# A change to a kernel

A Trainium2 kernel in raw Bass. Each change is traced through the code before it is run; then its result is given, and at the end why.

## The inputs

From the reference program:

~~~python
D_MODEL = 2048
BATCH = 1
SEQ = 512
DEPTH = 1
NSA_HEADS = 16
NSA_GROUPS = 4
NSA_HPG = NSA_HEADS // NSA_GROUPS
NSA_DIM = 64
NSA_WIDTH = NSA_HEADS * NSA_DIM
KV_WIDTH = NSA_GROUPS * NSA_DIM
N_KV_STREAMS = 6
CMP_BLOCK = 32
CMP_STRIDE = 16
CMP_HIDDEN = 256
SEL_BLOCK = 64
SEL_TOPK = 16
WINDOW = 512
QUERY_BLOCK = 128
SGU_GROUPS = 8
SGU_GROUP_DIM = 128
SGU_WIDTH = SGU_GROUPS * SGU_GROUP_DIM
SGU_CHUNK = 128
N_BRANCHES = 2
MEM_TOKENS = 256
MEM_HEADS = 4
MEM_DIM = 128
MEM_WIDTH = MEM_HEADS * MEM_DIM
FFN_HIDDEN = (8 * D_MODEL + 3 * 256 - 1) // (3 * 256) * 256
NORM_EPS = 1e-6
MASK_VALUE = -1e30
FORCED_SCORE = 1e6
IN_SPLITS = (NSA_WIDTH, N_KV_STREAMS * KV_WIDTH, NSA_HEADS * 3, SGU_WIDTH, SGU_WIDTH, N_BRANCHES * D_MODEL)
IN_WIDTH = sum(IN_SPLITS)
kernel_name = "hybrid_nsa_sgu_gated_block"
~~~

The reference program's inputs, by name, type and shape:

~~~text
x: float32 [1, 512, 2048]
mem: float32 [1, 256, 2048]
norm_mix_g: float32 [1, 2048]
w_in: float32 [1, 2048, 8752]
cmp_pe_k: float32 [1, 32, 64]
cmp_k_w1: float32 [1, 2048, 256]
cmp_k_b1: float32 [1, 256]
cmp_k_w2: float32 [1, 256, 64]
cmp_pe_v: float32 [1, 32, 64]
cmp_v_w1: float32 [1, 2048, 256]
cmp_v_b1: float32 [1, 256]
cmp_v_w2: float32 [1, 256, 64]
sgu_ln_g: float32 [1, 1024]
sgu_ln_b: float32 [1, 1024]
sgu_ws: float32 [1, 8, 128, 128]
sgu_b: float32 [1, 8, 128]
w_proj_a: float32 [1, 1024, 2048]
w_proj_b: float32 [1, 1024, 2048]
w_mix_out: float32 [1, 2048, 2048]
norm_cross_g: float32 [1, 2048]
norm_mem_g: float32 [1, 2048]
w_mq: float32 [1, 2048, 512]
w_mkv: float32 [1, 2048, 1024]
w_mo: float32 [1, 512, 2048]
norm_ffn_g: float32 [1, 2048]
w_ffn_in: float32 [1, 2048, 11264]
w_ffn_out: float32 [1, 5632, 2048]
norm_final_g: float32 [2048]
~~~

## The kernel

This version passes the check below. Parts that the changes do not touch are left out, as marked.

~~~python
import concourse.bass as bass
from concourse import mybir
from contextlib import ExitStack
F32 = mybir.dt.float32
F32R = mybir.dt.float32r
BF16 = mybir.dt.bfloat16
ACT = mybir.ActivationFunctionType
ALU = mybir.AluOpType
AX = mybir.AxisListType
P = 128
T = 512
TC = T // P
D = 2048
DK = D // P
MEM = 256
MC = MEM // P
HEADS, GROUPS, HD = 16, 4, 64
# ... lines 18 to 21 left out
SG = 8
MH = 4
# ... lines 24 to 28 left out
KIB = 1024
# ... lines 30 to 35 left out
class Phase:
    def __init__(self, prev, panels, quarters=4, groups=1, dmas=1):
# ... lines 38 to 54 left out
    def group(self, i, u):
        return self.group0 + self.ng * (2 * i + u)
    def at(self, p):
        return p // 2, p % 2
# ... lines 59 to 72 left out
    at, left, spent = [], list(range(tiles)), 0
    for step, cost in enumerate(costs):
# ... lines 75 to 84 left out
    ph, prev = {}, None
# ... lines 86 to 95 left out
def build(nc, x, mem, norm_mix_g, w_in, cmp_pe_k, cmp_k_w1, cmp_k_b1, cmp_k_w2, cmp_pe_v, cmp_v_w1,
# ... lines 97 to 99 left out
    PH = plan()
    ds = bass.ds
    with ExitStack() as ctx:
        def sem(name):
            return ctx.enter_context(nc.semaphore(name))
        base = (nc.sbuf_base + 63) // 64 * 64
        A = base + 32 * KIB
        B = A + 64 * KIB
        B2 = B + 32 * KIB
        C = B + 64 * KIB
        K = C + 40 * KIB
        def at(name, shape, dt, offset):
            return nc.alloc_sbuf_tensor_at(name, shape, dt, offset=offset)
# ... lines 113 to 115 left out
        act_hi = at("act_hi", [P, DK, T], F32R, A)
        act_lo = at("act_lo", [P, DK, T], F32R, A + 32 * KIB)
        x_rows = at("x_rows", [P, TC, D], F32, B)
        junk = at("junk", [P, D], F32, B2)
        small_rows = at("small_rows", [116, P], F32, C)
        kv_src = at("kv_src", [P, 2, GROUPS, T], F32, B2)
# ... lines 122 to 127 stand in the diff
        v_kv = at("v_kv", [P, 2, TC, 256], F32, C + 16 * KIB)
        k_t = at("k_t", [HD, 2, GROUPS, T], F32, C + 24 * KIB)
        qs = at("qs", [HD, HPG, T], F32, B)
# ... lines 131 to 133 left out
        o_parts = at("o_parts", [P, 2, 2, 3, HD], F32, B + 24 * KIB)
# ... lines 135 to 137 left out
        ws_rows = at("ws_rows", [P, SG, P], F32, B)
# ... lines 139 to 147 left out
        ws_t = at("ws_t", [P, SG, P], F32, C + 32 * KIB)
        rows_bc = at("rows_bc", [P, 2, 3, P], F32, C + 36 * KIB)
        gate_in = at("gate_in", [P, 2, 2, T], F32, C)
# ... lines 151 to 153 left out
        mem_rows = at("mem_rows", [P, MC, D], F32, C + 20 * KIB)
        x_cols = at("x_cols", [P, 2, TC, P], F32, C + 36 * KIB)
        mem_cols = at("mem_cols", [P, 2, MC, P], F32, C + 8 * KIB)
        xt = at("xt", [P, DK, T], F32, B)
        sq = at("sq", [P, 2, T], F32, C)
        sumsq = at("sumsq", [P, T], F32, C + 4 * KIB)
        rms_bc = at("rms_bc", [P, T], F32, C + 6 * KIB)
# ... lines 161 to 176 left out
        gated = at("gated", [P, T], F32, C + 32 * KIB)
# ... lines 178 to 183 left out
        spot = [K]
        def const(name, shape, dt=F32):
            size = mybir.dt.size(dt)
            for n in shape[1:]:
                size *= n
            t = at(name, shape, dt, spot[0])
            spot[0] += (size + 31) // 32 * 32
            return t
        ident = const("ident", [P, P])
# ... lines 193 to 196 left out
        valid = const("valid", [P, 1])
        eps = const("eps", [P, 1])
        cols = const("cols", [P, 116])
        ss = const("ss", [P, TC])
        rstd = const("rstd", [P, TC])
        bn = const("bn", [P, TC, 2, 6])
        mv_stat = const("mv_stat", [P, TC, 2])
        ln_rstd = const("ln_rstd", [P, TC])
        ln_shift = const("ln_shift", [P, TC])
        gates = const("gates", [P, TC, 48])
# ... lines 207 to 213 stand in the diff
        assert spot[0] <= nc.sbuf_usable_end, spot[0]
        G_MIX, G_CROSS, G_MEM, G_FFN, G_FINAL, PE_K, PE_V, B1_K, B1_V = 0, 16, 32, 48, 64, 80, 96, 112, 114
        bank = [ctx.enter_context(nc.psum_tensor(f"bank{b}", [P, T], F32)) for b in range(8)]
        merge_dram = nc.dram_tensor("merge_gates", [2 * DK * P, T], F32, kind="Internal").ap()
        raw_landed = [sem("raw_landed0"), sem("raw_landed1")]
# ... lines 219 to 221 left out
        banks_read = sem("banks_read")
# ... lines 223 to 239 left out
        ws_masked = sem("ws_masked")
        ws_turned = sem("ws_turned")
        ws_ready = sem("ws_ready")
# ... lines 243 to 257 left out
        kv_turned = sem("kv_turned")
        kv_rows_done = sem("kv_rows_done")
# ... lines 260 to 271 left out
        gates_open = sem("gates_open")
# ... lines 273 to 286 left out
        gates_landed = [sem("gates_landed0"), sem("gates_landed1")]
# ... lines 288 to 291 left out
        mem_landed = sem("mem_landed")
# ... lines 293 to 304 left out
        norm_inv = sem("norm_inv")
        xg_done = sem("xg_done")
        xg_hi = sem("xg_hi")
        xg_lo = sem("xg_lo")
        mvt_turned = sem("mvt_turned")
        mv_ready = sem("mv_ready")
# ... lines 311 to 317 left out
        m_pv = sem("m_pv")
        mo_hi_done = sem("mo_hi_done")
# ... lines 320 to 326 stand in the diff
        y_done = sem("y_done")
        y_turned = sem("y_turned")
# ... lines 329 to 331 left out
        def wait(eng, s, value):
            if not isinstance(value, int) or value > 0:
                eng.wait_ge(s, value)
        def runs(eng, n, body, peel=False):
            if peel:
                body(0)
            if n - peel > 0:
                with eng.Fori(1 if peel else 0, n) as i:
                    body(i)
# ... lines 341 to 346 left out
        GATE_TILES = 8 * DK
        HEAD_START = 3 * 3 * T
# ... lines 349 to 356 stand in the diff
        wo_v = w_mix_out[0].rearrange("(k p) n -> p k n", p=P)
        mq_v = w_mq[0].rearrange("(k p) n -> p k n", p=P)
# ... lines 359 to 365 left out
        def _(sp):
            def panel(ph, i, u, parts):
                s = ph.slot(u)
                wait(sp, split_done, ph.quarter(i, u) - ph.nq)
                for k0, k1, src in parts:
                    sp.dma_start(raw[:, s, k0:k1, 0:src.shape[2]], src).then_inc(raw_landed[s], 16)
# ... lines 372 to 376 left out
            for c in range(0, TC, 2):
                sp.dma_start(x_rows[:, c], x_v[:, c]).then_inc(x_landed[c], 16)
            columns(PH["c"], w_in_v, C_KV, peel=True)
            sp.wait_ge(turned, DK)
            for s, w in enumerate((cmp_k_w1, cmp_v_w1)):
                sp.dma_start(w1[s][:], w[0].rearrange("(k p) n -> p k n", p=P)).then_inc(w1_landed, 16)
# ... lines 383 to 389 left out
            ph = PH["ab"]
            def ab(i):
# ... lines 392 to 405 stand in the diff
                for u in range(2):
                    n = i * 2 + u
                    panel(ph, i, u, [(0, 16, wo_v[:, :, ds(n * P, P)])])
                    wait(sp, quarters_done, ph.quarter(i, u) - ph.nq)
                    sp.dma_start(x_cols[:, u], x_v[:, :, ds(n * P, P)]).then_inc(xcol_landed[u], 16)
            runs(sp, ph.n // 2, wo, peel=True)
            columns(PH["mk"], mkv_v, 0)
# ... lines 413 to 415 left out
            def mo(i):
                for u in range(2):
                    panel(ph, i, u, [(4 * j, 4 * j + 4, mo_v[:, :, ds((i * 2 + u) * 512 + j * P, P)]) for j in range(4)])
# ... lines 419 to 428 left out
            for c in range(TC):
                sp.wait_ge(y_done, c + 1)
                sp.dma_start(out_v[:, c], y_rows[:, c]).then_inc(stored, 16)
            sp.wait_ge(stored, 16 * TC)
        @block.tensor
        def _(pe):
# ... lines 435 to 446 left out
            def group(ph, i, u, hi, lo, n=T, m=P, extra=None, ready=None):
                g = ph.group(i, u)
                b = (ph.group0 + u) % 2
                wait(pe, banks_read, g - 1)
                dst = bank[b][0:m, 0:n]
                for q in range(ph.nq):
                    if extra and q == ph.nq - 1:
                        extra(dst)
                    if ready:
                        pe.wait_ge(ready[0], ready[1] + 4 * q + 4)
                    quarter(ph, i, u, q, dst, hi, lo, q == 0, q == ph.nq - 1, 4 * q, m)
# ... lines 458 to 495 left out
            for g in range(GROUPS):
                for hh in range(2):
                    mm = pe.matmul(bank[3][0:NCMP, g * HD:(g + 1) * HD], hid_t[1][:, hh, g * NCMP:(g + 1) * NCMP],
                                   w2[:, 1, hh], start=hh == 0, stop=hh == 1)
            mm.then_inc(cmp_out, 1)
            ph = PH["v"]
            pe.wait_ge(cmp_ready, 2)
            def kv_values(i):
# ... lines 504 to 517 stand in the diff
                mm = pe.transpose(bank[2][:, c * 48:(c + 1) * 48], gate_t[:, c * P:(c + 1) * P], ident[0:48, 0:48])
            mm.then_inc(kv_turned, 1)
            pe.wait_ge(gates_done, 1)
            ph = PH["merge"]
            def attention(j):
                n0 = j * ITEMS
                def gate_tiles(tiles):
                    for k in tiles:
                        p, t = divmod(k, DK)
                        if t == 0:
                            pe.wait_ge(banks_read, j * 8 + ph.group0 + p - 1)
# ... lines 529 to 533 left out
                for step in range(STEPS):
                    tiles = TILES_AT[step]
# ... lines 536 to 572 left out
                    if 0 <= step - PV_LAG < ITEMS:
# ... lines 574 to 582 left out
                        else:
                            for kj in range(qi + 1):
                                mm = pe.matmul(o, prob_t[:, t % 3, kj], v_kv[:, b - 1, kj, ds(j * HD, HD)], start=kj == 0, stop=kj == qi)
                        mm.then_inc(pv_done, 1)
                    if step >= OT_LAG and (step - OT_LAG) % 6 == 0:
                        unit = (step - OT_LAG) // 6
                        qi = unit % TC
                        pe.wait_ge(o_summed, j * UNITS + unit + 1)
                        if unit >= 2:
# ... lines 592 to 601 stand in the diff
                wait(pe, v_rows_done, n - 1)
                for c in range(TC):
                    mm = pe.transpose(bank[2 + u][:, c * P:(c + 1) * P], sv_t[:, u, c * P:(c + 1) * P], ident[:])
                mm.then_inc(v_turned, 1)
            def sgu_v(i):
                for u in range(2):
# ... lines 608 to 614 stand in the diff
            def mix(n, u):
                pe.wait_ge(vn_done, n + 1)
                wait(pe, mix_copied, n - 1)
                if isinstance(n, int) and n < 2:
                    pe.wait_ge(v_rows_done, SG)
                for c in range(TC):
                    mm = pe.matmul(bank[2 + u][:, c * P:(c + 1) * P], vn[:, u, c], ws_t[:, ds(n, 1), :],
# ... lines 622 to 632 left out
            def ab(i):
                for u in range(2):
                    for a, (h, l) in enumerate(((oa_hi, oa_lo), (ob_hi, ob_lo))):
                        wait(pe, banks_read, ph.group(i, u) + a - 1)
                        dst = bank[(ph.group0 + a) % 2][:]
# ... lines 638 to 643 left out
            def wo(i):
                for u in range(2):
# ... lines 646 to 649 left out
                    group(ph, i, u, hi16, lo16, extra=residual,
                          ready=(merge_lo_done, 0) if isinstance(i, int) and u == 0 else None)
# ... lines 652 to 654 left out
                    for c in range(MC):
                        mm = pe.transpose(bank[2 + u][:, c * P:(c + 1) * P], mem_cols[:, u, c], ident[:])
                    mm.then_inc(mem_turned, 1)
            runs(pe, ph.n // 2, wo, peel=True)
# ... lines 659 to 672 stand in the diff
                    group(ph, i, u, hm_h, hm_l, n=MEM)
                    pe.wait_ge(banks_read, ph.group(i, u) + 1)
                    wait(pe, mv_ready, i * 2 + u - 1)
                    for c in range(MC):
# ... lines 677 to 684 stand in the diff
                    h, q = divmod(step, 4)
# ... lines 686 to 691 stand in the diff
                    h, qi = divmod(t, TC)
                    if qi == 0:
# ... lines 694 to 709 stand in the diff
                    for c in range(MC):
                        mm = pe.matmul(bank[6 + h % 2][:, qi * P:(qi + 1) * P], mv_rows[:, c, h * P:(h + 1) * P],
                                       m_prob_t[:, t % 3, c], start=c == 0, stop=c == MC - 1)
                    mm.then_inc(m_pv, 1)
            pe.wait_ge(mo_lo_done, MH)
            ph = PH["mo"]
            def mo(i):
                for u in range(2):
                    for j in range(4):
# ... lines 719 to 725 stand in the diff
                for t in range(TC):
                    mm = pe.transpose(bank[2 + u][:, t * P:(t + 1) * P], x_out[:, u, t * P:(t + 1) * P], ident[:])
                mm.then_inc(y_turned, 1)
            tiles = 0
            for c, nk in enumerate(FFN_CHUNKS):
                ph = PH[f"f{c}"]
# ... lines 732 to 737 stand in the diff
                last = c == len(FFN_CHUNKS) - 1
                def fo(i):
                    for u in range(2):
                        group(ph, i, u, lambda k: ff_hi[:, k], lambda k: ff_lo[:, k],
                              ready=(ff_lo_done, tiles - nk) if isinstance(i, int) and u == 0 else None)
                        if last and not (isinstance(i, int) and i == 0 and u == 0):
                            turn_out(i * 2 + u - 1, 1 - u)
                runs(pe, ph.n // 2, fo, peel=True)
# ... lines 746 to 751 left out
        def _(dve):
            def split(ph, i, u, width=P, quarters=None):
                s = ph.slot(u)
                for q in quarters or range(ph.nq):
                    if q == 0:
                        dve.wait_ge(raw_landed[s], ph.landed(i, u))
                    n = ph.quarter(i, u) + q
                    wait(dve, quarters_done, n - ph.nq + 1)
                    src = raw[:, s, 4 * q:4 * q + 4, 0:width]
                    dve.tensor_copy(w_hi[:, q, :, 0:width], src).then_inc(hi_done, 1)
                    dve.wait_ge(hi_done, n + 1)
                    dve.tensor_tensor(w_lo[:, q, :, 0:width], src, w_hi[:, q, :, 0:width].bitcast(F32), ALU.subtract).then_inc(split_done, 1)
            def split_all(ph, start=0, peel=False):
                def body(i):
                    for u in range(2):
                        split(ph, i, u)
                if start == 0:
                    runs(dve, ph.n // 2, body, peel)
                else:
                    with dve.Fori(start, ph.n // 2) as i:
                        body(i)
# ... lines 773 to 860 left out
            dve.scalar_tensor_tensor(out=ln_shift[:], in0=mv_stat[:, :, 0], scalar=-1.0, in1=ln_rstd[:],
                                     op0=ALU.mult, op1=ALU.mult).then_inc(ln_ready, 1)
# ... lines 863 to 868 left out
            def mem_low(n, u):
                dve.wait_ge(mem_hi, n + 1)
                dve.scalar_tensor_tensor(out=hm_lo[:, ds(n, 1), :], in0=bank[2 + u][:, 0:MEM],
                                         scalar=cols[:, ds(n + G_MEM, 1)], in1=hm_hi[:, ds(n, 1), :].bitcast(F32),
                                         op0=ALU.mult, op1=ALU.subtract).then_inc(mem_lo, 1)
# ... lines 874 to 878 left out
            runs(dve, ph.n // 2, wo, peel=True)
            def inverse(n, buf):
                dve.wait_ge(norm_root, n + 1)
                dve.reciprocal(buf[:], buf[:]).then_inc(norm_inv, 1)
                dve.wait_ge(norm_inv, n + 1)
            def normed(k, done, gain):
                wait(dve, xg_hi, done + k - 1)
                wait(dve, xg_lo, done + k - 1)
                dve.scalar_tensor_tensor(out=xg[:, k % 2], in0=xt[:, k], scalar=cols[:, gain + k:gain + k + 1],
# ... lines 888 to 907 stand in the diff
                    dve.wait_ge(m_qk, t + 1)
                    wait(dve, m_exp, t - 3)
                    dve.tensor_reduce(neg_max[:, t % 4:t % 4 + 1], bank[2 + t % 2][:, 0:MEM], AX.X, ALU.max, negate=True).then_inc(m_max, 1)
                    dve.wait_ge(m_exp, t + 1)
                    dve.reciprocal(coef[:, 0, t % 3:t % 3 + 1], den[:, 0, t % 3:t % 3 + 1]).then_inc(m_inv, 1)
# ... lines 913 to 924 stand in the diff
                    dve.tensor_tensor(mo_lo[:, h], bank[6 + h % 2][:], mo_hi[:, h].bitcast(F32), ALU.subtract).then_inc(mo_lo_done, 1)
# ... lines 926 to 938 stand in the diff
            dve.wait_ge(norm_root, 3)
            dve.reciprocal(rstd[:], ss[:]).then_inc(rstd_done, 1)
# ... lines 941 to 943 left out
            for c in range(TC):
                dve.scalar_tensor_tensor(out=y_rows[:, c], in0=y_rows[:, c], scalar=rstd[:, c:c + 1], in1=final_g_bc[:],
                                         op0=ALU.mult, op1=ALU.mult).then_inc(y_done, 1)
        @block.scalar
        def _(act):
# ... lines 949 to 960 left out
            for s, w in enumerate((cmp_k_w2, cmp_v_w2)):
                act.dma_start(w2[:, s], w[0].rearrange("(k p) n -> p k n", p=P)).then_inc(sgu_landed, 16)
# ... lines 963 to 982 left out
            def cmp_streams(i):
                for u in range(2):
                    src = result(ph, i, u)
# ... lines 986 to 988 left out
                    a.then_inc(banks_read, 1)
            runs(act, ph.n // 2, cmp_streams)
            ph = PH["q"]
            def queries(i):
                for u in range(2):
                    act.activation(q_t[:, ds(i * 2 + u, 1), :], result(ph, i, u)[:], ACT.Copy, scale=HD ** -0.5).then_inc(banks_read, 1)
            runs(act, ph.n // 2, queries)
            for s in range(2):
                for hh in range(2):
                    act.wait_ge(hid_done, 2 * s + hh + 1)
                    act.activation(hid_t[s][:, hh], bank[4 + 2 * s + hh][:, 0:GROUPS * NCMP], ACT.Gelu_apprx_tanh,
                                   bias=cols[:, B1_K + 2 * s + hh:B1_K + 2 * s + hh + 1]).then_inc(hid_act, 1)
            ph = PH["k"]
            def keys(i):
                for u in range(2):
                    src = result(ph, i, u)
                    for g in range(2):
                        a = act.activation(k_t[:, ds(i, 1), 2 * u + g, :], src[g * HD:(g + 1) * HD, :], ACT.Copy)
                    a.then_inc(banks_read, 1)
            runs(act, ph.n // 2, keys)
            act.wait_ge(cmp_out, 1)
            act.activation(kc_t[:], bank[2][0:HD, 0:GROUPS * NCMP], ACT.Copy).then_inc(cmp_ready, 1)
            act.wait_ge(cmp_out, 2)
            act.activation(vc[:].rearrange("n g d -> n (g d)"), bank[3][0:NCMP, 0:GROUPS * HD], ACT.Copy).then_inc(cmp_ready, 1)
            ph = PH["v"]
            def values(i):
                for u in range(2):
                    n = i * 2 + u
# ... lines 1017 to 1027 stand in the diff
            def attention(j):
                n0 = j * ITEMS
                for pr in range(2):
                    if pr == 1:
                        act.activation(vcg[:], vc[:, ds(j, 1), :].rearrange("n a d -> n (a d)"), ACT.Copy).then_inc(staged, 1)
                    for e in range(2):
                        act.activation(qs[:, 2 * pr + e], q_t[e * HD:(e + 1) * HD, ds(j * 2 + pr, 1), :], ACT.Copy).then_inc(staged, 1)
                for step in range(STEPS):
# ... lines 1036 to 1047 left out
                    if step >= OT_LAG and (step - OT_LAG) % 6 == 0:
                        unit = (step - OT_LAG) // 6
                        act.wait_ge(o_turned, j * UNITS + unit + 1)
                        act.activation(oa_hi[:, ds(j * 2 + unit // TC, 1), unit % TC * P:(unit % TC + 1) * P],
                                       bank[6 + unit % 2][:, 6 * HD:6 * HD + P], ACT.Copy).then_inc(oa_hi_done, 1)
                    for k in (QUARTERS_AT[step - 1] if step else []) + (QUARTERS_AT[step] if step == STEPS - 1 else []):
                        if k % 4 == 3:
# ... lines 1055 to 1057 left out
                            act.activation(gate_out[:, p % 2], bank[(ph.group0 + p) % 2][:], ACT.Copy).then_inc(banks_read, 1)
                            act.wait_ge(banks_read, j * 8 + ph.group0 + p + 1)
                            act.dma_start(merge_dram[ds((j * 8 + p) * P, P), :], gate_out[:, p % 2]).then_inc(gate_stored[p % 2], 16)
# ... lines 1061 to 1069 stand in the diff
                act.activation(v_rows[:, :, ds(n * P, P)], bank[2 + u][:].rearrange("p (c f) -> p c f", c=TC), ACT.Copy).then_inc(v_rows_done, 1)
            def sgu_v(i):
                for u in range(2):
                    n = i * 2 + u
                    src = result(ph, i, u)
                    wait(act, v_turned, n - 1)
# ... lines 1076 to 1082 stand in the diff
            act.wait_ge(ln_ready, 2)
            ph = PH["su"]
            def mix_out(n, u):
                act.wait_ge(mix_done, n + 1)
                wait(act, ob_done, n)
                act.activation(mixed[:].rearrange("p c t -> p (c t)"), bank[2 + u][:], ACT.Copy).then_inc(mix_copied, 1)
                act.wait_ge(ob_done, n + 1)
                act.activation(ob_hi[:, ds(n, 1), :], ob[:], ACT.Copy).then_inc(ob_hi_done, 1)
            def rows_in(n, u):
                for r, src in enumerate((sgu_ln_g[0], sgu_ln_b[0], sgu_b[0].rearrange("g t -> (g t)"))):
                    act.dma_start(rows_bc[:, u, r], src[ds(n * P, P)].partition_broadcast(P)).then_inc(rows_landed[u], 16)
            def sgu_u(i):
                for u in range(2):
                    n = i * 2 + u
                    wait(act, vn_done, n - 1)
                    for c in range(TC):
                        a = act.activation(vz[:, u, c], v_rows[:, c, ds(n * P, P)], ACT.Identity,
                                           scale=ln_rstd[:, c:c + 1], bias=ln_shift[:, c:c + 1])
                    a.then_inc(vz_done, 1)
                    src = result(ph, i, u)
                    wait(act, ob_done, n - 1)
                    act.activation(ut[:, u], src[:], ACT.Gelu_apprx_tanh).then_inc(banks_read, 1)
# ... lines 1105 to 1110 left out
            runs(act, ph.n // 2 - 1, sgu_u, peel=True)
# ... lines 1112 to 1114 left out
            def merge_hi(n, u):
                act.wait_ge(merge_done, n + 1)
                act.activation(act_hi[:, ds(n, 1), :], merged[:, u], ACT.Copy).then_inc(merge_hi_done, 1)
# ... lines 1118 to 1128 stand in the diff
                    act.activation(pb[:, u], src[:], ACT.Copy).then_inc(banks_read, 1)
            ab(0)
            ab(1)
            act.wait_ge(mem_landed, 16)
            for c in range(MC):
                wait(act, mem_sq, c)
                act.activation(mem_junk[:], mem_rows[:, c], ACT.Square, accum_out=ss[:, c:c + 1]).then_inc(mem_sq, 1)
            act.wait_ge(mem_sq, MC)
            act.activation(rstd[:, 0:MC], ss[:, 0:MC], ACT.Sqrt, scale=1.0 / D, bias=eps[:]).then_inc(mem_rms, 1)
# ... lines 1138 to 1142 left out
            def wo(i):
                for u in range(2):
# ... lines 1145 to 1149 left out
                    src = result(ph, i, u)
                    wait(act, summed, n - 1)
                    act.activation(sq[:, u], src[:], ACT.Square).then_inc(squared, 1)
                    act.activation(xt[:, ds(n, 1), :], src[:], ACT.Copy).then_inc(banks_read, 1)
                    act.wait_ge(mem_turned, n + 1)
                    act.activation(hm_hi[:, ds(n, 1), :], bank[2 + u][:, 0:MEM], ACT.Copy, scale=cols[:, ds(n + G_MEM, 1)]).then_inc(mem_hi, 1)
            runs(act, ph.n // 2, wo, peel=True)
            def root(n, buf):
                act.wait_ge(norm_sum, n + 1)
                act.activation(buf[:], bank[4][:], ACT.Sqrt, scale=1.0 / D, bias=eps[:]).then_inc(norm_root, 1)
# ... lines 1160 to 1172 stand in the diff
                if n < 4:
                    act.activation(mk_t[:, n], src[:, 0:MEM], ACT.Copy).then_inc(banks_read, 1)
                else:
                    wait(act, mvt_turned, n - 5)
# ... lines 1177 to 1182 stand in the diff
                    h = step // 4 - 1
                    act.activation(mq_t[:, h], result(ph, h // 2, h % 2)[:], ACT.Copy, scale=P ** -0.5).then_inc(banks_read, 1)
                t = step - M_LAG
                if 0 <= t < M_ITEMS:
                    act.wait_ge(m_max, t + 1)
# ... lines 1188 to 1194 stand in the diff
                    act.activation(mo_hi[:, h], bank[6 + h % 2][:], ACT.Copy).then_inc(mo_hi_done, 1)
            def add_out(ph, i, u, g, n, tile, total):
                src = result(ph, i, u, g, g + 1 if ph.ng > 1 else None)
                wait(act, added, n - 1)
                act.activation(add_in[:, g % 2 if ph.ng > 1 else u], src[:], ACT.Copy).then_inc(banks_read, 1)
            def square(n, tile, b, buf, sq0):
# ... lines 1201 to 1206 stand in the diff
                    for j in range(4):
                        n = (i * 2 + u) * 4 + j
# ... lines 1209 to 1219 stand in the diff
                ph = PH[f"f{c}"]
                act.wait_ge(added, n_add)
# ... lines 1222 to 1228 stand in the diff
                    act.activation(ff_hi[:, ds(i, 1), :], ff[:], ACT.Copy).then_inc(ff_hi_done, 1)
                runs(act, nk, fi, peel=c == 0)
                tiles += nk
                ph = PH[f"o{c}"]
                last = c == len(FFN_CHUNKS) - 1
                def y_out(n, u):
                    act.wait_ge(y_turned, n + 1)
                    act.activation(y_rows[:, :, ds(n * P, P)], bank[2 + u][:].rearrange("p (c f) -> p c f", c=TC), ACT.Copy).then_inc(y_copied, 1)
                def fo(i):
                    for u in range(2):
                        n = i * 2 + u
                        src = result(ph, i, u)
                        wait(act, added, n_add + n - 1)
                        act.activation(add_in[:, u], src[:], ACT.Copy).then_inc(banks_read, 1)
# ... lines 1243 to 1255 left out
            act.activation(ss[:], bank[4][:, 0:TC], ACT.Sqrt, scale=1.0 / D, bias=eps[:]).then_inc(norm_root, 1)
        @block.gpsimd
        def _(pool):
# ... lines 1259 to 1275 left out
            for s in range(2):
                for g in range(GROUPS):
                    src = kv_src[:, s, g].rearrange("p (n k a) -> p a k n", k=8, a=2)[:, 0]
# ... lines 1279 to 1312 left out
            def ab(i):
                for u in range(2):
# ... lines 1315 to 1322 left out
                    pool.tensor_tensor(act_lo[:, ds(n, 1), :], merged[:, u], act_hi[:, ds(n, 1), :].bitcast(F32), ALU.subtract).then_inc(merge_lo_done, 1)
# ... lines 1324 to 1331 left out
            def split_lo(k, done):
                pool.wait_ge(xg_hi, done + k + 1)
                pool.tensor_tensor(act_lo[:, k], xg[:, k % 2], act_hi[:, k].bitcast(F32), ALU.subtract).then_inc(xg_lo, 1)
# ... lines 1335 to 1342 left out
            clear(sumsq, 2)
            ph = PH["mo"]
            def mo(i):
                for u in range(2):
                    for j in range(4):
                        n = (i * 2 + u) * 4 + j
                        pool.wait_ge(banks_read, ph.group(i, u) + j + 1)
                        pool.tensor_tensor(xt[:, ds(n, 1), :], xt[:, ds(n, 1), :], add_in[:, j % 2], ALU.add).then_inc(added, 1)
                        if not (isinstance(i, int) and n == 0):
# ... lines 1352 to 1365 stand in the diff
                    pool.tensor_tensor(ff_lo[:, ds(i, 1), :], ff[:], ff_hi[:, ds(i, 1), :].bitcast(F32), ALU.subtract).then_inc(ff_lo_done, 1)
                runs(pool, nk, fi, peel=c == 0)
                tiles += nk
                ph = PH[f"o{c}"]
                last = c == len(FFN_CHUNKS) - 1
                def fo(i):
                    for u in range(2):
                        n = i * 2 + u
                        pool.wait_ge(banks_read, ph.group(i, u) + 1)
# ... lines 1375 to 1403 left out
~~~

## The check

Each version is built for the chip and then run in the instruction-level simulator with its race detector on. The run must end, and the outputs must be finite and agree with the reference within bounds. A version can fail by a data race, a semaphore race, a deadlock, NaN or inf, wrong values, a read of memory that it has not written, or a refusal by the build. The simulator fills memory that was never written with NaN and refuses most reads of bytes that still belong to an earlier tile.

## Change 1, to the kernel above

~~~diff
--- before.py
+++ after.py
@@ -122,6 +122,7 @@
         blocks = [at(f"blocks_{s}", [P, 16, GROUPS, NCMP], F32, B2 + (16 + 8 * s) * KIB) for s in range(2)]
         w1 = [at(f"w1_{s}", [P, 16, CMP_HID], F32, B + 16 * KIB * s) for s in range(2)]
         hid_t = [at(f"hid_t_{s}", [P, 2, GROUPS * NCMP], F32, C + (16 + s) * KIB) for s in range(2)]
+        w2 = at("w2", [P, 2, 2, HD], F32, C + 18 * KIB)
         vt = at("vt", [P, 2, T], F32, B2)
         gate_t = at("gate_t", [48, T], F32, B2 + 4 * KIB)
         q_t = at("q_t", [P, 8, T], F32, C)
@@ -207,7 +208,7 @@
         kc_t = const("kc_t", [HD, GROUPS * NCMP])
         vc = const("vc", [NCMP, GROUPS, HD])
         vcg = const("vcg", [NCMP, HD])
-        w2 = const("w2", [P, 2, 2, HD])
+        ffn_rms_bc = const("ffn_rms_bc", [P, T])
         neg_max = const("neg_max", [P, 4])
         den = const("den", [P, 2, 6])
         coef = const("coef", [P, 2, 6])
@@ -320,7 +321,8 @@
         mo_lo_done = sem("mo_lo_done")
         copied = sem("copied")
         added = sem("added")
-        gated_done = sem("gated_done")
+        gate_scaled = sem("gate_scaled")
+        gate_silu = sem("gate_silu")
         ff_done = sem("ff_done")
         ff_hi_done = sem("ff_hi_done")
         ff_lo_done = sem("ff_lo_done")
@@ -349,8 +351,10 @@
         TILES_AT = spread(GATE_TILES, [step_cost(items, step, T_LAG, PV_LAG) - (0 if step else HEAD_START) for step in range(STEPS)])
         QUARTERS_AT = [[k // 4 for k in tiles if k % 4 == 3] for tiles in TILES_AT]
         AHEAD = 3
-        M_ITEMS, M_LAG = MH * TC, 5
-        M_STEPS = M_ITEMS + M_LAG + 3
+        M_ITEMS, M_LAG = MH * TC, 4
+        M_T_LAG, M_PV_LAG = M_LAG + 2, M_LAG + 3
+        M_STEPS = M_ITEMS + M_PV_LAG + 1
+        NORMED_AT = (0, 0, 3, 2, 2, 2, 2, 2)
         w_in_v = w_in[0].rearrange("(k p) n -> p k n", p=P)
         wa_v = w_proj_a[0].rearrange("(k p) n -> p k n", p=P)
         wb_v = w_proj_b[0].rearrange("(k p) n -> p k n", p=P)
@@ -392,14 +396,15 @@
                 for u in range(2):
                     n = i * 2 + u
                     panel(ph, i, u, [(0, 8, wa_v[:, :, ds(n * P, P)]), (8, 16, wb_v[:, :, ds(n * P, P)])])
-                    if isinstance(i, int) and i == 0 and u == 0:
+                    if isinstance(i, int) and u == 0:
                         sp.wait_ge(ob_lo_done, SG)
                         for b in range(2):
                             sp.wait_ge(gate_stored[b], 16 * DK)
-                        sp.dma_start(mem_rows[:], mem[0].rearrange("(c p) n -> p c n", p=P)).then_inc(mem_landed, 16)
                     wait(sp, merge_done, n - 1)
                     for b in range(2):
                         sp.dma_start(gate_in[:, u, b], merge_dram[ds(n * P + b * DK * P, P), :]).then_inc(gates_landed[u], 16)
+                if isinstance(i, int):
+                    sp.dma_start(mem_rows[:], mem[0].rearrange("(c p) n -> p c n", p=P)).then_inc(mem_landed, 16)
             runs(sp, ph.n // 2, ab, peel=True)
             ph = PH["wo"]
             def wo(i):
@@ -504,14 +509,18 @@
                 for u in range(2):
                     n = i * 2 + u
                     group(ph, i, u, hi16, lo16)
-                    pe.wait_ge(banks_read, ph.group(i, u) + 1)
-                    wait(pe, kv_rows_done, n - 1)
-                    for c in range(TC):
-                        mm = pe.transpose(bank[2 + u][:, c * P:(c + 1) * P], vt[:, u, c * P:(c + 1) * P], ident[:])
-                    mm.then_inc(kv_turned, 1)
+                    if not (isinstance(i, int) and n == 0):
+                        turn_values(n - 1, 1 - u)
+            def turn_values(n, u):
+                pe.wait_ge(banks_read, PH["v"].group0 + n + 1)
+                wait(pe, kv_rows_done, n - 1)
+                for c in range(TC):
+                    mm = pe.transpose(bank[2 + u][:, c * P:(c + 1) * P], vt[:, u, c * P:(c + 1) * P], ident[:])
+                mm.then_inc(kv_turned, 1)
             runs(pe, ph.n // 2, kv_values, peel=True)
             ph = PH["g"]
             group(ph, 0, 0, hi16, lo16, m=48)
+            turn_values(3, 1)
             pe.wait_ge(banks_read, ph.groups_end())
             pe.wait_ge(kv_rows_done, 4)
             for c in range(TC):
@@ -592,10 +601,6 @@
                             pe.wait_ge(oa_lo_done, j * UNITS + unit - 1)
                         pe.transpose(bank[6 + unit % 2][:, 6 * HD:6 * HD + P], o_rows[:, unit % 2], ident[:]).then_inc(o_turned, 1)
             runs(pe, GROUPS, attention)
-            pe.wait_ge(ws_masked, 1)
-            for g in range(SG):
-                mm = pe.transpose(bank[4 + g // 4][:, (g % 4) * P:(g % 4 + 1) * P], ws_rows[:, g], ident[:])
-            mm.then_inc(ws_turned, 1)
             ph = PH["sv"]
             def turn_v(n, u):
                 pe.wait_ge(banks_read, ph.group0 + n + 1)
@@ -608,7 +613,13 @@
                     group(ph, i, u, hi16, lo16)
                     if not (isinstance(i, int) and i == 0 and u == 0):
                         turn_v(i * 2 + u - 1, 1 - u)
-            runs(pe, ph.n // 2, sgu_v, peel=True)
+            sgu_v(0)
+            pe.wait_ge(ws_masked, 1)
+            for g in range(SG):
+                mm = pe.transpose(bank[4 + g // 4][:, (g % 4) * P:(g % 4 + 1) * P], ws_rows[:, g], ident[:])
+            mm.then_inc(ws_turned, 1)
+            with pe.Fori(1, ph.n // 2) as i:
+                sgu_v(i)
             turn_v(ph.n - 1, 1)
             ph = PH["su"]
             pe.wait_ge(ws_ready, 2)
@@ -659,14 +670,16 @@
             def norm_total(src, tiles):
                 pe.wait_ge(summed, tiles)
                 pe.matmul(bank[4][:], ones[:], src[:], start=True, stop=True).then_inc(norm_sum, 1)
-            norm_total(sumsq, DK)
             pe.wait_ge(mem_lo, DK)
             hm_h, hm_l = (lambda k: hm_hi[:, k]), (lambda k: hm_lo[:, k])
             ph = PH["mk"]
             def mem_keys(i):
                 for u in range(2):
                     group(ph, i, u, hm_h, hm_l, n=MEM)
-            runs(pe, ph.n // 2, mem_keys)
+            group(ph, 0, 0, hm_h, hm_l, n=MEM)
+            norm_total(sumsq, DK)
+            group(ph, 0, 1, hm_h, hm_l, n=MEM)
+            mem_keys(1)
             ph = PH["mv"]
             def mem_values(i):
                 for u in range(2):
@@ -677,8 +690,6 @@
                         mm = pe.transpose(bank[2 + u][:, c * P:(c + 1) * P], mv_t[:, u, c * P:(c + 1) * P], ident[:])
                     mm.then_inc(mvt_turned, 1)
             runs(pe, ph.n // 2, mem_values, peel=True)
-            pe.wait_ge(xg_lo, DK)
-            pe.wait_ge(mv_ready, 4)
             ph = PH["mq"]
             for step in range(M_STEPS):
                 if step < 16:
@@ -686,6 +697,8 @@
                     i, u = ph.at(h)
                     if q == 0:
                         pe.wait_ge(banks_read, ph.group0 + h - 1)
+                    if h == 0:
+                        pe.wait_ge(xg_lo, 4 * q + 4)
                     quarter(ph, i, u, q, bank[(ph.group0 + h) % 2][:], hi16, lo16, q == 0, q == 3, 4 * q)
                 t = step - M_LAG
                 if 0 <= t < M_ITEMS:
@@ -694,16 +707,18 @@
                         pe.wait_ge(banks_read, ph.group0 + h + 1)
                     wait(pe, m_exp, t - 1)
                     pe.matmul(bank[2 + t % 2][:, 0:MEM], mq_t[:, h, qi * P:(qi + 1) * P], mk_t[:, h], start=True, stop=True).then_inc(m_qk, 1)
-                t = step - M_LAG - 1
+                t = step - M_T_LAG
                 if 0 <= t < M_ITEMS:
                     pe.wait_ge(m_norm, t + 1)
                     wait(pe, m_ptc, t - 1)
                     for c in range(MC):
                         mm = pe.transpose(bank[4 + t % 2][:, c * P:(c + 1) * P], m_prob_n[:, t % 3, c * P:(c + 1) * P], ident[:])
                     mm.then_inc(m_pt, 1)
-                t = step - M_LAG - 2
+                t = step - M_PV_LAG
                 if 0 <= t < M_ITEMS:
                     h, qi = divmod(t, TC)
+                    if t == 0:
+                        pe.wait_ge(mv_ready, 4)
                     pe.wait_ge(m_ptc, t + 1)
                     if qi == 0:
                         wait(pe, mo_lo_done, h - 1)
@@ -719,7 +734,6 @@
                         wait(pe, banks_read, ph.group(i, u) + j - 1)
                         quarter(ph, i, u, j, bank[(ph.group0 + j) % 2][:], lambda k: mo_hi[:, k], lambda k: mo_lo[:, k], True, True, 0)
             runs(pe, ph.n // 2, mo)
-            norm_total(sumsq, 2 * DK)
             def turn_out(n, u):
                 pe.wait_ge(added, n + 3 * DK + 1)
                 wait(pe, y_copied, n - 1)
@@ -732,6 +746,8 @@
                 def fi(i):
                     for u in range(2):
                         group(ph, i, u, hi16, lo16, ready=(xg_lo, DK) if c == 0 and u == 0 and isinstance(i, int) else None)
+                        if c == 0 and u == 0 and isinstance(i, int):
+                            norm_total(sumsq, 2 * DK)
                 runs(pe, ph.n // 2, fi, peel=c == 0)
                 tiles += nk
                 ph = PH[f"o{c}"]
@@ -888,20 +904,23 @@
                                          in1=rms_bc[:], op0=ALU.mult, op1=ALU.mult).then_inc(xg_done, 1)
             split(PH["mk"], 0, 0)
             mem_low(DK - 1, 1)
+            split(PH["mk"], 0, 1)
             inverse(0, rms_bc)
             k = 0
-            for n in range(1, 8):
-                for _ in range(3 if n < 3 else 2):
+            for n in range(2, 8):
+                for _ in range(NORMED_AT[n]):
                     normed(k, 0, G_CROSS)
                     k += 1
                 split(PH["mk" if n < 4 else "mv"], n % 4 // 2, n % 2)
-            assert k == DK
             quarters = [(PH["mq"], p, q) for p in range(4) for q in range(4)] + [(PH["mo"], 0, q) for q in range(4)]
             def split_next():
                 m, p, q = quarters.pop(0)
                 split(m, *m.at(p), quarters=(q,))
             for _ in range(AHEAD):
                 split_next()
+            while k < DK:
+                normed(k, 0, G_CROSS)
+                k += 1
             for step in range(M_STEPS):
                 t = step - M_LAG
                 if 0 <= t < M_ITEMS:
@@ -913,12 +932,12 @@
                     dve.wait_ge(m_inv, t + 1)
                     wait(dve, m_pt, t - 2)
                     dve.tensor_scalar(m_prob_n[:, t % 3], m_prob[:, t % 3], coef[:, 0, t % 3:t % 3 + 1], None, ALU.mult).then_inc(m_norm, 1)
-                t = step - M_LAG - 1
+                t = step - M_T_LAG
                 if 0 <= t < M_ITEMS:
                     dve.wait_ge(m_pt, t + 1)
                     wait(dve, m_pv, t - 2)
                     dve.tensor_copy(m_prob_t[:, t % 3].rearrange("p c q -> p (c q)"), bank[4 + t % 2][:, 0:MEM]).then_inc(m_ptc, 1)
-                t = step - M_LAG - 3
+                t = step - M_PV_LAG - 1
                 if t >= 0 and t % TC == TC - 1:
                     h = t // TC
                     dve.wait_ge(mo_hi_done, h + 1)
@@ -926,13 +945,26 @@
                 if quarters and step < 16 + 4 - AHEAD:
                     split_next()
             assert not quarters
+            def gained_low(n):
+                dve.wait_ge(xg_hi, DK + n + 1)
+                dve.scalar_tensor_tensor(out=act_lo[:, ds(n, 1), :], in0=xt[:, ds(n, 1), :], scalar=cols[:, ds(n + G_FFN, 1)],
+                                         in1=act_hi[:, ds(n, 1), :].bitcast(F32), op0=ALU.mult, op1=ALU.subtract).then_inc(xg_lo, 1)
             split(PH["mo"], 0, 1)
-            split_all(PH["mo"], start=1)
-            split(PH["f0"], 0, 0)
-            inverse(1, rms_bc)
-            for k in range(DK):
-                normed(k, DK, G_FFN)
-            split(PH["f0"], 0, 1)
+            def mo(i):
+                for u in range(2):
+                    for q in range(4):
+                        split(PH["mo"], i, u, quarters=(q,))
+                        gained_low((i * 2 + u - 2) * 4 + q)
+            with dve.Fori(1, PH["mo"].n // 2) as i:
+                mo(i)
+            for u in range(2):
+                for q in range(4):
+                    if u == 1:
+                        gained_low(DK - 4 + q)
+                    split(PH["f0"], 0, u, quarters=(q,))
+                    if u == 0:
+                        gained_low(DK - 8 + q)
+            inverse(1, ffn_rms_bc)
             split_all(PH["f0"], start=1)
             for name in ("o0", "f1", "o1", "f2", "o2"):
                 split_all(PH[name])
@@ -1017,11 +1049,18 @@
                     src = result(ph, i, u)
                     wait(act, kv_turned, n - 1)
                     act.activation(vt[:, u], src[:], ACT.Copy).then_inc(banks_read, 1)
-                    act.wait_ge(kv_turned, n + 1)
-                    act.activation(v_kv[:, ds(i, 1), :, u * P:(u + 1) * P], bank[2 + u][:].rearrange("p (c f) -> p c f", c=TC), ACT.Copy).then_inc(kv_rows_done, 1)
+                    if u == 1:
+                        value_rows(n - 1, i, 0)
+                    elif not (isinstance(i, int) and n == 0):
+                        value_rows(n - 1, i - 1, 1)
+            def value_rows(n, i, u):
+                act.wait_ge(kv_turned, n + 1)
+                dst = v_kv[:, i] if isinstance(i, int) else v_kv[:, ds(i, 1)].rearrange("p a c f -> p (a c) f")
+                act.activation(dst[:, :, u * P:(u + 1) * P], bank[2 + u][:].rearrange("p (c f) -> p c f", c=TC), ACT.Copy).then_inc(kv_rows_done, 1)
             runs(act, ph.n // 2, values, peel=True)
             ph = PH["g"]
             act.activation(gate_t[:], result(ph, 0, 0)[0:48, :], ACT.Copy).then_inc(banks_read, 1)
+            value_rows(3, 1, 1)
             act.wait_ge(kv_turned, 5)
             act.activation(gates[:].rearrange("p c g -> p (c g)"), bank[2][:, 0:TC * 48], ACT.Sigmoid).then_inc(gates_done, 1)
             ph = PH["merge"]
@@ -1061,9 +1100,6 @@
             runs(act, GROUPS, attention, peel=True)
             act.wait_ge(oa_lo_done, GROUPS * UNITS)
             act.dma_start(ws_rows[:], sgu_ws[0].rearrange("g t s -> t g s")).then_inc(ws_landed, 16)
-            act.wait_ge(ws_turned, 1)
-            for h in range(2):
-                act.activation(ws_t[:, 4 * h:4 * h + 4].rearrange("p g t -> p (g t)"), bank[4 + h][:], ACT.Copy).then_inc(ws_ready, 1)
             ph = PH["sv"]
             def v_out(n, u):
                 act.wait_ge(v_turned, n + 1)
@@ -1076,7 +1112,12 @@
                     act.activation(sv_t[:, u], src[:], ACT.Gelu_apprx_tanh).then_inc(banks_read, 1)
                     if not (isinstance(i, int) and n == 0):
                         v_out(n - 1, 1 - u)
-            runs(act, ph.n // 2, sgu_v, peel=True)
+            sgu_v(0)
+            act.wait_ge(ws_turned, 1)
+            for h in range(2):
+                act.activation(ws_t[:, 4 * h:4 * h + 4].rearrange("p g t -> p (g t)"), bank[4 + h][:], ACT.Copy).then_inc(ws_ready, 1)
+            with act.Fori(1, ph.n // 2) as i:
+                sgu_v(i)
             v_out(ph.n - 1, 1)
             act.wait_ge(ln_stats, 3 * TC)
             act.activation(ln_shift[:], mv_stat[:, :, 1], ACT.Sqrt, bias=eps[:]).then_inc(ln_sqrt, 1)
@@ -1118,11 +1159,11 @@
             def ab(i):
                 for u in range(2):
                     n = i * 2 + u
-                    act.wait_ge(gates_landed[u], i * 32 + 32)
-                    act.activation(gate_in[:, u], gate_in[:, u], ACT.Sigmoid).then_inc(gates_open, 1)
                     src = result(ph, i, u, 0, 2)
                     wait(act, merge_done, n - 1)
                     act.activation(pa[:, u], src[:], ACT.Copy).then_inc(banks_read, 1)
+                    act.wait_ge(gates_landed[u], i * 32 + 32)
+                    act.activation(gate_in[:, u], gate_in[:, u], ACT.Sigmoid).then_inc(gates_open, 1)
                     if not (isinstance(i, int) and n == 0):
                         merge_hi(n - 1, 1 - u)
                     src = result(ph, i, u, 1, 4)
@@ -1160,13 +1201,13 @@
             def split_hi(k, done):
                 act.wait_ge(xg_done, done + k + 1)
                 act.activation(act_hi[:, k], xg[:, k % 2], ACT.Copy).then_inc(xg_hi, 1)
-            root(0, rms_bc)
             k = 0
             for n in range(8):
-                if n > 0:
-                    for _ in range(3 if n < 3 else 2):
-                        split_hi(k, 0)
-                        k += 1
+                if n == 1:
+                    root(0, rms_bc)
+                for _ in range(NORMED_AT[n]):
+                    split_hi(k, 0)
+                    k += 1
                 ph = PH["mk" if n < 4 else "mv"]
                 i, u = n % 4 // 2, n % 2
                 src = result(ph, i, u)
@@ -1177,6 +1218,9 @@
                     act.activation(mv_t[:, u], src[:, 0:MEM], ACT.Copy).then_inc(banks_read, 1)
                     act.wait_ge(mvt_turned, n - 3)
                     act.activation(mv_rows[:, :, (n - 4) * P:(n - 3) * P], bank[2 + u][:, 0:MEM].rearrange("p (c f) -> p c f", c=MC), ACT.Copy).then_inc(mv_ready, 1)
+            while k < DK:
+                split_hi(k, 0)
+                k += 1
             ph = PH["mq"]
             for step in range(M_STEPS + 1):
                 if step in (4, 8, 12, 16):
@@ -1188,7 +1232,7 @@
                     wait(act, m_norm, t - 2)
                     act.activation(m_prob[:, t % 3], bank[2 + t % 2][:, 0:MEM], ACT.Exp, bias=neg_max[:, t % 4:t % 4 + 1],
                                    accum_out=den[:, 0, t % 3:t % 3 + 1]).then_inc(m_exp, 1)
-                t = step - M_LAG - 3
+                t = step - M_PV_LAG - 1
                 if t >= 0 and t % TC == TC - 1:
                     h = t // TC
                     act.wait_ge(m_pv, TC * (h + 1))
@@ -1201,6 +1245,8 @@
                 act.wait_ge(added, n + 1)
                 wait(act, summed, sq0 - 1)
                 act.activation(buf, xt[:, ds(tile, 1), :], ACT.Square).then_inc(squared, 1)
+            def gained_high(n):
+                act.activation(act_hi[:, ds(n, 1), :], xt[:, ds(n, 1), :], ACT.Copy, scale=cols[:, ds(n + G_FFN, 1)]).then_inc(xg_hi, 1)
             ph = PH["mo"]
             def mo(i):
                 for u in range(2):
@@ -1209,11 +1255,11 @@
                         add_out(ph, i, u, j, n, n, DK)
                         if not (isinstance(i, int) and n == 0):
                             square(n - 1, n - 1, 1 - j % 2, sq[:, 1 - j % 2], DK + n - 1)
+                            gained_high(n - 1)
             runs(act, ph.n // 2, mo, peel=True)
             square(DK - 1, DK - 1, 1, sq[:, 1], 2 * DK - 1)
-            root(1, rms_bc)
-            for k in range(DK):
-                split_hi(k, DK)
+            gained_high(DK - 1)
+            root(1, ffn_rms_bc)
             tiles = 0
             n_add = DK
             for c, nk in enumerate(FFN_CHUNKS):
@@ -1222,7 +1268,9 @@
                 def fi(i):
                     src = result(ph, i, 0)
                     wait(act, ff_done, tiles + i)
-                    act.activation(gated[:], src[:], ACT.Silu).then_inc(banks_read, 1)
+                    act.activation(gated[:], src[:], ACT.Copy).then_inc(banks_read, 1)
+                    act.wait_ge(gate_scaled, 2 * (tiles + i) + 1)
+                    act.activation(gated[:], gated[:], ACT.Silu).then_inc(gate_silu, 1)
                     src = result(ph, i, 1)
                     act.activation(up[:], src[:], ACT.Copy).then_inc(banks_read, 1)
                     act.wait_ge(ff_done, tiles + i + 1)
@@ -1352,14 +1400,18 @@
                             total(sumsq, sq[:, 1 - j % 2], n - 1 + DK)
             runs(pool, ph.n // 2, mo, peel=True)
             total(sumsq, sq[:, 1], 2 * DK - 1)
-            for k in range(DK):
-                split_lo(k, DK)
             clear(sumsq_f, 3)
+            pool.wait_ge(norm_inv, 2)
             tiles = 0
             for c, nk in enumerate(FFN_CHUNKS):
                 ph = PH[f"f{c}"]
                 def fi(i):
+                    pool.wait_ge(banks_read, ph.group(i, 0) + 1)
+                    pool.tensor_tensor(gated[:], gated[:], ffn_rms_bc[:], ALU.mult).then_inc(gate_scaled, 1)
+                    pool.wait_ge(gate_silu, tiles + i + 1)
+                    pool.tensor_tensor(gated[:], gated[:], ffn_rms_bc[:], ALU.mult).then_inc(gate_scaled, 1)
                     pool.wait_ge(banks_read, ph.group(i, 1) + 1)
+                    pool.wait_ge(gate_scaled, 2 * (tiles + i) + 2)
                     wait(pool, ff_lo_done, i + tiles)
                     pool.tensor_tensor(ff[:], gated[:], up[:], ALU.mult).then_inc(ff_done, 1)
                     pool.wait_ge(ff_hi_done, i + tiles + 1)
~~~

### Trace

1. Hunks in order.
 - `w2` goes from a constant to C+18 KiB. `ffn_rms_bc` [P,T] joins the constants.
 - `gated_done` becomes `gate_scaled` and `gate_silu`.
 - Lags become M_LAG 4, M_T_LAG 6, M_PV_LAG 7; `NORMED_AT` appears.
 - SP: the `mem_rows` load follows ab(0).
 - PE: value transposes run one panel late; the `ws` transposes come after sgu_v(0); `norm_total` moves past the first mk group and the first f0 group; the `xg_lo`/`mv_ready` waits move into the mq loop.
 - DVE: normed tiles are redistributed; `gained_low` replaces the FFN norm.
 - ACT: matching moves, plus `value_rows` and `gained_high`; Silu comes after a Pool scale.
 - Pool: two multiplies by `ffn_rms_bc` per gate tile.

2. `w2`: 2*2*64*4 = 1024 bytes, C+18 to C+19 KiB. `hid_t[1]` starts at C+17 KiB and takes 992 bytes; `q_t` ends at C+16. `v_kv` covers C+16 to C+24. Its first write is `value_rows`, after `act.wait_ge(cmp_out, 2)`, which follows the last matmul reading `w2`. MATMULs complete in program order, so the earlier `w2[:, 0]` reads are done too. No printed buffer crosses the bytes earlier.

3. Space: the constants grow by 1024 bytes net. K is base + 200 KiB. The printed constants now sum to 6176 bytes; lines 193 to 196 and the exact base are absent, so the total cannot be formed. It remains a small risk.

4. Value panels, 0 to 3. PE: group 0, group 1, turn 0, group 2, turn 1, group 3, turn 2, gate group, turn 3. ACT: vt 0, vt 1, rows 0, vt 2, rows 1, vt 3, rows 2, gate_t, rows 3.
 - vt slot reuse: panel 2 waits `kv_turned` 1, so turn 0 has read slot 0.
 - Bank reuse: turn 2 waits `kv_rows_done` 1.
 - Does rows 0 wait on something behind it? It needs turn 0, which needs only `banks_read` for panel 0. No cycle.
 - In the Fori, `value_rows(n - 1, i - 1, 1)` addresses stream 0 through a [P,4,256] view, matching the source shape. `gate_t` at B2+4 KiB lies past `vt` (4 KiB). Gate transposes still wait `kv_rows_done` 4.

5. `ws`: does ACT block PE? ACT runs sgu_v(0) and then waits `ws_turned`; PE issues those transposes after sgu_v(0). Banks 4 and 5 are not used by sv (0, 1, 2, 3). `ws_rows` at B is now live while `sv_t` and `v_rows` are first written; those offsets are left out, so no finding rests there. `ws_ready` 2 is still awaited before su.

6. ab: SP waits `ob_lo_done` and `gate_stored` at u = 0 and issues `mem_rows` after u = 1. The u = 1 gate load waits `merge_done` 0, that is, nothing, so it does not hang. ACT needs `mem_landed` only after ab(1). The Sigmoid now follows the pa copy; `gates_landed` is still awaited directly before it. Pool's waits there are left out.

7. mk/mv. DVE: split panel 0, mem_low(15), split panel 1, inverse. PE group 0 needs `mem_lo` 16 and the first split; then `norm_total`, then group 1. ACT copies panel 0, does `root` at n = 1 and copies panel 1. DVE's `inverse` wait therefore ends. `NORMED_AT` sums to 13; DVE and ACT both do 3, 2, 2, 2, 2, 2 before panels 2 to 7 and 3 after. Middle: normed(9) waits `xg_hi` 8, given by ACT at panel 5. Tail: DVE splits mq quarters 0 to 2, then norms 13 to 15; ACT does split_hi(13) only after panel 7, which depends on no later DVE work. PE quarter 3 waits `xg_lo` 16. No cycle. ACT now writes `mk_t[0]` before `root`; its offset is left out.

8. Score loop. qk t = 0 at step 4 writes bank 2, which ACT read for `mv_rows`; PE no longer waits `mv_ready` there. Is that a bank conflict? qk waits `banks_read` at `ph.group0 + h + 1`, given by the mq copy, which ACT queues after all four `mv_rows` reads. The Trainium skill makes ScalarE's queue strict FIFO, and its copies run one behind another, so the later increment covers the earlier reads. It covers `mk_t` too. `mv_rows` is guarded by `mv_ready` 4 at PV t = 0.
 - Ring slots: transpose t waits `m_ptc` t-1; `m_prob_n` waits `m_pt` t-2; `m_prob_t` waits `m_pv` t-2. These counts do not depend on the lag.
 - Steps: norm t at t+4, transpose at t+6, PV at t+7, output at t+8. M_STEPS = 24, so t = 15 finishes at step 23. Quarters: 3 + 17 = 20, and the assertion holds.
 - Split s+3 needs PE quarter s-1; nothing ahead of that quarter on PE needs DVE step s.

9. mo. DVE splits panel 2 quarter q, then gained_low(q); panel 3 goes with 4+q, f0 panel 0 with 8+q. gained_low(7) needs gained_high(7), done at ACT's tile 8; PE has quarters for tile 8 by then. In f0 panel 1, gained_low(12+q) precedes the split, which needs f0 group 0 quarter q, which needs `xg_lo` 16+4q+4. At q = 3 that is 32, reached by gained_low(15) just before. The wait is met.
 - Overwrite: the mq matmuls reading `act_hi` precede the mo matmuls on PE, and gained_high follows a mo result. `xt[n]` is final after `added` n+1, which `square` awaits just before gained_high.
 - Semaphore race on `xg_lo`: the first 16 come from Pool, the next from DVE. PE waited 16 before mq, upstream of the first gained_high, so no wait has two possible suppliers.

10. Second norm: ACT `root(1)` needs `norm_sum` 2, issued after f0 group 0, which needs no ACT work past gained_high(15). DVE splits f0 panel 1 before `inverse(1, ...)`, so PE and DVE do not block each other. `ffn_rms_bc` is written by ACT, inverted by DVE and read by Pool after `norm_inv` 2. `clear` is left out, and so is `sumsq_f`'s place.

11. FFN tile 0: ACT copies the gate; Pool multiplies after `banks_read`, giving `gate_scaled` 1; ACT Silu; Pool multiplies again, giving 2; Pool waits 2 and forms `ff`. Tile 1 uses 3 and 4. ACT's next overwrite waits `ff_done`. The value is silu(g·r)·r·u, equal to the normed form because r is per token and the gain sits in `act_hi`/`act_lo`. Pool touches only SBUF. The scaled Copy and the `scalar_tensor_tensor` have the forms of `hm_hi` and `mem_low`.

12. Weighing: every traced wait closes. The riskiest new access is qk into bank 2 without `mv_ready`, closed by `pe.wait_ge(banks_read, ph.group0 + h + 1)`. Residual risk lies in unseen offsets (`sv_t`, `mk_t`, `sumsq_f`) and the constant space. The forecast is a pass.

Verdict before the run: it passes the check (chance of passing: 80 in 100).

### Result

The version passed the check.

## Why change 1 passed

A near version read memory that it had not written, or went out of bounds:

~~~text
RuntimeError: Attempt to read data for sbuf tensor rms_bc_99 (id: 56) accessed memory that's potentially conflicting with
  - ff_lo_115 (line 112, 
~~~

From that version to this one:

~~~diff
--- before.py
+++ after.py
@@ -123,4 +123,5 @@
         w1 = [at(f"w1_{s}", [P, 16, CMP_HID], F32, B + 16 * KIB * s) for s in range(2)]
         hid_t = [at(f"hid_t_{s}", [P, 2, GROUPS * NCMP], F32, C + (16 + s) * KIB) for s in range(2)]
+        w2 = at("w2", [P, 2, 2, HD], F32, C + 18 * KIB)
         vt = at("vt", [P, 2, T], F32, B2)
         gate_t = at("gate_t", [48, T], F32, B2 + 4 * KIB)
@@ -208,9 +209,8 @@
         vc = const("vc", [NCMP, GROUPS, HD])
         vcg = const("vcg", [NCMP, HD])
-        w2 = const("w2", [P, 2, 2, HD])
+        ffn_rms_bc = const("ffn_rms_bc", [P, T])
         neg_max = const("neg_max", [P, 4])
         den = const("den", [P, 2, 6])
         coef = const("coef", [P, 2, 6])
-        print("FREE", nc.sbuf_usable_end - spot[0])
         assert spot[0] <= nc.sbuf_usable_end, spot[0]
         G_MIX, G_CROSS, G_MEM, G_FFN, G_FINAL, PE_K, PE_V, B1_K, B1_V = 0, 16, 32, 48, 64, 80, 96, 112, 114
@@ -965,5 +965,5 @@
                     if u == 0:
                         gained_low(DK - 8 + q)
-            inverse(1, rms_bc)
+            inverse(1, ffn_rms_bc)
             split_all(PH["f0"], start=1)
             for name in ("o0", "f1", "o1", "f2", "o2"):
@@ -1260,5 +1260,5 @@
             square(DK - 1, DK - 1, 1, sq[:, 1], 2 * DK - 1)
             gained_high(DK - 1)
-            root(1, rms_bc)
+            root(1, ffn_rms_bc)
             tiles = 0
             n_add = DK
@@ -1408,7 +1408,7 @@
                 def fi(i):
                     pool.wait_ge(banks_read, ph.group(i, 0) + 1)
-                    pool.tensor_tensor(gated[:], gated[:], rms_bc[:], ALU.mult).then_inc(gate_scaled, 1)
+                    pool.tensor_tensor(gated[:], gated[:], ffn_rms_bc[:], ALU.mult).then_inc(gate_scaled, 1)
                     pool.wait_ge(gate_silu, tiles + i + 1)
-                    pool.tensor_tensor(gated[:], gated[:], rms_bc[:], ALU.mult).then_inc(gate_scaled, 1)
+                    pool.tensor_tensor(gated[:], gated[:], ffn_rms_bc[:], ALU.mult).then_inc(gate_scaled, 1)
                     pool.wait_ge(banks_read, ph.group(i, 1) + 1)
                     pool.wait_ge(gate_scaled, 2 * (tiles + i) + 2)
~~~

The weak place was how long the second RMS value stays live. FFN normalisation moved out of `xg` into the gate: Pool runs `pool.tensor_tensor(gated[:], gated[:], ffn_rms_bc[:], ALU.mult)` twice on every `fi` trip, so the value must last through all three chunks.

The line that keeps it right is `ffn_rms_bc = const("ffn_rms_bc", [P, T])`. `const` starts at `spot = [K]`, C + 40 KiB, and advances `spot[0]` by each size, so no printed phase buffer at A, B or C reuses those bytes.

The near version read `rms_bc[:]` there. That buffer is 2 KiB at C + 6 KiB, inside the reused area. The message says a read of `rms_bc` met bytes potentially conflicting with `ff_lo`. `ff_lo`'s offset is not printed, but Pool writes `ff_lo` at the end of each trip, and the next read of `rms_bc` follows; which trip failed first is not shown. In the passing version the last printed reads of `rms_bc` are the cross-attention `normed` calls, before the FFN.

The constant area had to hold 2048 more bytes. `w2`, 1024 bytes, moved to C + 18 KiB, dead before `v_kv` covers it. That it moved to make room is likely, from the removed `print("FREE", ...)`. The rule, that for most reads a tensor's bytes must still be its own, comes from the message and the task's check.

On a chip. No chip run of this version is shown, and a pass in the simulator leaves that open.

The trace in hindsight. No step decided the near fault. Step 1 records `ffn_rms_bc` among the constants, step 3 counts the growth and step 10 names its writers and its reader, yet none asks why `rms_bc` at C + 6 KiB would not survive the FFN; step 12 instead names qk into bank 2 as riskiest.

Step 8 is false in "its copies run one behind another": the Trainium skill says back-to-back ACTIVATEs overlap by about 93 ns. The order still holds: PE waits `xg_lo` 16 before step 4, which follows three `split_hi` copies issued after the last `mv_rows` read.

Step 9 is false in "PE waited 16 before mq": the change removes that wait, and PE now waits `xg_lo` 16 at mq quarter 3, as step 7 says. The conclusion stands, because that quarter precedes the mo matmuls and so the first `gained_high`.

Recounted and right: 6176 bytes, 13 normed tiles, 24 steps, 20 quarters, `xg_lo` 32. The result settles, for the checker, the space doubt and the unseen offsets in steps 3, 5, 7, 10 and 12.

To carry over. When a change defers the use of a computed value into a later phase's loop, check that its buffer's bytes outlive that loop, against every buffer placed at a fixed offset there; a fresh allocation must also fit.
